# A change to a kernel

A Trainium2 kernel in raw Bass. Each change is traced through the code before it is run; then its result is given, and at the end why.

## The inputs

From the reference program:

~~~python
D_MODEL = 1024
BATCH = 1
SEQ = 256
DEPTH = 2
N_MEM = 256
BRANCH_WIDTH = 512
N_BRANCH = 3
MLA_HEADS = 8
MLA_NOPE = 64
MLA_ROPE = 32
MLA_QK = MLA_NOPE + MLA_ROPE
MLA_V = BRANCH_WIDTH // MLA_HEADS
Q_RANK = 384
KV_RANK = 256
ROPE_THETA = 10000.0
Q_BLOCK = 128
SG_CHUNK = 128
SG_GROUPS = 4
SG_WIDTH = BRANCH_WIDTH
X_HEADS = 4
X_HEAD_DIM = BRANCH_WIDTH // X_HEADS
D_FF = 2688
N_EXPERTS = 8
TOP_K = 2
D_FF_EXPERT = 3584
N_DENSE = (DEPTH + 1) // 2
N_MOE = DEPTH // 2
EPS = 1e-6
P_DQ = Q_RANK
P_DKV = KV_RANK
P_KR = MLA_ROPE
P_SG = 2 * SG_WIDTH
P_XQ = X_HEADS * X_HEAD_DIM
P_GATE = N_BRANCH * D_MODEL
P_TOTAL = P_DQ + P_DKV + P_KR + P_SG + P_XQ + P_GATE
SPLITS = [P_DQ, P_DQ + P_DKV, P_DQ + P_DKV + P_KR, P_DQ + P_DKV + P_KR + P_SG,
          P_DQ + P_DKV + P_KR + P_SG + P_XQ]
kernel_name = 'hybrid_mla_sgmlp_mem_moe_encoder'
~~~

The reference program's inputs, by name, type and shape:

~~~text
x: float32 [1, 256, 1024]
mem: float32 [1, 256, 1024]
positions: int32 [1, 256]
g_mix: float32 [2, 1024]
w_in: float32 [2, 1024, 5280]
g_q: float32 [2, 384]
g_kv: float32 [2, 256]
w_uq: float32 [2, 384, 768]
w_uk: float32 [2, 256, 512]
w_uv: float32 [2, 256, 512]
g_sg: float32 [2, 512]
w_s: float32 [2, 4, 128, 128]
b_s: float32 [2, 4, 128]
g_mem: float32 [1024]
w_mkv: float32 [2, 1024, 1024]
w_br: float32 [2, 3, 512, 1024]
b_gate: float32 [2, 3, 1024]
w_out: float32 [2, 1024, 1024]
g_ffn: float32 [2, 1024]
dense_w1: float32 [1, 1024, 2688]
dense_w3: float32 [1, 1024, 2688]
dense_w2: float32 [1, 2688, 1024]
w_router: float32 [1, 1024, 8]
moe_w1: float32 [1, 8, 1024, 3584]
moe_w3: float32 [1, 8, 1024, 3584]
moe_w2: float32 [1, 8, 3584, 1024]
g_final: float32 [1024]
~~~

## The kernel

This version passes the check below. Parts that the changes do not touch are left out, as marked.

~~~python
from contextlib import ExitStack
import numpy as np
import concourse.bass as bass
from concourse import mybir
F32 = mybir.dt.float32
F32R = mybir.dt.float32r
I32 = mybir.dt.int32
U32 = mybir.dt.uint32
ALU = mybir.AluOpType
ACT = mybir.ActivationFunctionType
AX_X = mybir.AxisListType.X
P = 128
CAP = 128
# ... lines 14 to 19 stand in the diff
EPS = 1e-6
TWO_PI = 6.283185307179586
# ... lines 22 to 24 left out
def plan_psum(depth, heads, x_heads, fcd, nblk):
    groups, used, turn = {}, [0] * 8, [0]
    def take(name, bank=None, among=(0, 1, 2, 3, 6, 7)):
        if bank is None:
            bank = among[turn[0] % len(among)]
# ... lines 30 to 39 stand in the diff
            take(("mv", l, t))
        for n in range(4):
            take(("nT", 3 * l + 1, n))
        for name in ("cq", "ckv", "sv", "su", "qx"):
            for t in range(2):
                take((name, l, t))
# ... lines 46 to 55 stand in the diff
            if step[0] != "O":
                take((step[0], l) + step[1:])
# ... lines 58 to 99 left out
def mixer_steps(heads, x_heads):
    steps = []
    fill = [(n, d) for n in (1, 2) for d in range(8)]
# ... lines 103 to 122 left out
def build(nc, x, mem, positions, g_mix, w_in, g_q, g_kv, w_uq, w_uk, w_uv, g_sg, w_s, b_s, g_mem,
          w_mkv, w_br, b_gate, w_out, g_ffn, dense_w1, dense_w3, dense_w2, w_router, moe_w1, moe_w3,
          moe_w2, g_final, out):
    DEPTH, D, PT = w_in.shape
    SEQ = x.shape[1]
    QR, KVR = g_q.shape[1], g_kv.shape[1]
    SG = g_sg.shape[1]
    G = w_s.shape[1]
    NBR, BW = w_br.shape[1], w_br.shape[2]
    NOPE, ROPE, H, XH = 64, 32, 8, 4
    QK = NOPE + ROPE
    FD, FE, NE = dense_w1.shape[2], moe_w1.shape[3], moe_w1.shape[1]
    T, KD = SEQ // P, D // P
    KB = BW // P
    FCD, FCM = FD // P, FE // P
    BD, BM = 2, 4
    ND, NM = -(-FCD // BD), FCM // BM
# ... lines 140 to 144 left out
    JOBS = NE * (-(-SEQ // CAP))
# ... lines 146 to 148 left out
    with ExitStack() as ctx:
        def sb(name, shape, dt=F32):
            return ctx.enter_context(nc.sbuf_tensor(name, shape, dt))
        def sem(name):
            return ctx.enter_context(nc.semaphore(name))
# ... lines 154 to 160 left out
        hn = sb("hn", [P, T, D])
        hT = [sb(f"hT_{i}", [P, KD, SEQ], F32R) for i in ("hi", "lo")]
        mT = [sb(f"mT_{i}", [P, KD, SEQ], F32R) for i in ("hi", "lo")]
        yT = [sb(f"yT_{i}", [P, 2, KB, SEQ], F32R) for i in ("hi", "lo")]
        cqkv = sb("cqkv", [P, T, QR + KVR + ROPE])
        cT = sb("cT", [P, 5, SEQ])
        sgv = sb("sgv", [P, T * SG])
        qxT = sb("qxT", [P, XH, SEQ])
        mkT = sb("mkT", [P, XH, SEQ])
        mv = sb("mv", [P, T, BW])
        pbuf = sb("pbuf", [P, T * D])
        ident = sb("ident", [P, P])
        lower = sb("lower", [P, P])
# ... lines 174 to 181 stand in the diff
        pos_f = sb("pos_f", [P, T])
        cos_t = sb("cos_t", [P, T, ROPE // 2])
        sin_t = sb("sin_t", [P, T, ROPE // 2])
        sumsq = sb("sumsq", [P, 12])
        rin = sb("rin", [P, 10])
# ... lines 187 to 193 left out
        wrt = sb("wrt", [P, KD, NE])
# ... lines 195 to 209 left out
        v_sb = scratch[:, 3072:3072 + T * BW].rearrange("p (t c) -> p t c", t=T)
# ... lines 211 to 220 left out
        sv = sgv[:, :].rearrange("p (t c) -> p t c", t=T)
        bs_row = hn[:, 0, 0:G * P]
        ws_raw = hn[:, 1, 0:G * P].rearrange("p (g j) -> p g j", g=G)
        wsT = hn[:, 1, G * P:].rearrange("p (g j) -> p g j", g=G)
        sig = cT[:, 0:2, :]
        ang = qxT[:, 0, 0:4 * T * ROPE // 2].rearrange("p (n t r) -> p n t r", n=4, t=T)
# ... lines 227 to 232 stand in the diff
        silu_m = junk.rearrange("p (n s) -> p n s", n=2)
# ... lines 234 to 251 stand in the diff
        router_in = sem("router_in")
        gf_in = sem("gf_in")
        stored = sem("stored")
        raw_in = [sem(f"raw_in{i}") for i in range(RAW)]
        hi_ready = sem("hi_ready")
        lo_ready = sem("lo_ready")
        pool_step = sem("pool_step")
        consts = sem("consts")
# ... lines 260 to 268 left out
        vn_ready = sem("vn_ready")
# ... lines 270 to 276 left out
        silu_ready = sem("silu_ready")
        gap_ready = sem("gap_ready")
# ... lines 279 to 284 stand in the diff
        y_final = sem("y_final")
        def rows(w, c0, c1, r0=0, r1=None):
            r1 = w.shape[0] if r1 is None else r1
            return w[r0:r1, c0:c1].rearrange("(k p) c -> p k c", p=P)
        pieces, nth_piece = [], {}
        turn = 0
        def piece(key, slots, *parts, split=True, slot=None):
            nonlocal turn
            n_split = sum(1 for p in pieces if p[3] is not None)
            if slot is None:
                slot = turn % slots
                turn += 1
            nth_piece[key] = len(pieces)
            pieces.append((key, slot, parts, n_split if split else None))
        for l in range(DEPTH):
# ... lines 300 to 327 left out
            if l % 2 == 0:
                j = l // 2
                for b in range(ND + 1):
                    if b < ND:
                        z = min((b + 1) * BD * P, FD)
                        for name, w in (("w1", dense_w1), ("w3", dense_w3)):
                            piece((name, l, b), RAW, rows(w[j], b * BD * P, z))
                    if b:
# ... lines 336 to 341 stand in the diff
            if b:
                e_pieces += [("w2", b - 1, 0), ("w2", b - 1, 1)]
        e_pieces += [("w2", NM - 1, 0), ("w2", NM - 1, 1)]
# ... lines 345 to 351 stand in the diff
        def floats(n):
            return sum(src.shape[1] * src.shape[2] for src in pieces[n][2])
# ... lines 354 to 357 left out
        def full(eng, name, j=0):
            reached(eng, name, j)
            return banks[groups[name].bank]
        def read(eng, name, j=0):
            g = groups[name]
            eng.wait_ge(bank_free[g.bank], g.use + g.per * j)
        def free(ins, name):
            ins.then_inc(bank_free[groups[name].bank], 1)
# ... lines 366 to 373 left out
        def room(name, after=0):
            limit = marks[name][0] + after
            for m, n in enumerate(split_order):
                key, slot = pieces[n][:2]
                old = [("piece",) + pieces[split_order[m - SPLIT]][0]] if m >= SPLIT else []
                for q in range(n - 1, -1, -1):
                    if pieces[q][1] == slot:
                        if pieces[q][3] is None:
                            old.append(pieces[q][0])
                        break
                if slot >= MIX_RAW:
                    old.append(("o", key[1], T - 1))
                if any(marks[o][0] >= limit for o in old):
                    return m
# ... lines 388 to 407 stand in the diff
                           allow_small_or_imprecise_dtypes=True).then_inc(consts, 1)
            nc.gpsimd.iota(iota_e[:, :], pattern=[[1, NE]], base=0, channel_multiplier=0,
                           allow_small_or_imprecise_dtypes=True).then_inc(consts, 1)
            nc.gpsimd.memset(rank[:, :, :], -1.0).then_inc(consts, 1)
            nc.gpsimd.memset(comb[:, :, :], 0.0).then_inc(consts, 1)
        N_CONST = 6
        @block.tensor
        def _(pe):
            count, recording = 0, True
            def mark(ins, *names):
                nonlocal count
                count += 1
                ins.then_inc(products, 1)
                if recording:
                    for name in names:
                        marks[name] = [count, 0]
            def claim(name, j=0):
                g = groups[name]
                if g.use > 1:
                    pe.wait_ge(bank_free[g.bank], g.use - 1 + g.per * j)
                return banks[g.bank]
            def acc(bank, lhs, rhs, n):
                for k in range(n):
                    ins = nc.tensor.matmul(bank, lhs(k), rhs(k), start=(k == 0), stop=(k == n - 1))
                return ins
# ... lines 433 to 440 left out
            def weight(key, k):
                n = nth_piece[key]
                m = pieces[n][3]
                pe.wait_ge(lo_ready, m + 1)
                size = floats(n)
                return [w[:, m % SPLIT, 0:size].rearrange("p (k c) -> p k c", k=k) for w in (whi, wlo)]
            def raw_weight(key):
                n = nth_piece[key]
                raw_wait(pe, n)
                return raw[:, pieces[n][1], :]
# ... lines 451 to 459 stand in the diff
                    for t in range(T):
                        a = c * SEQ + t * P
                        ins = nc.tensor.transpose(b[:, a:a + P], src[:, t, tok(2 * n + c)], ident[:, :])
# ... lines 463 to 474 left out
            for l in range(DEPTH):
# ... lines 476 to 492 left out
                def transposed(name, src, norm=None):
                    for n in range(2):
                        w = weight((name, l, n), KD)
                        b = claim((name, l, n))
                        for c in range(2):
                            ins = acc3(b[:, c * SEQ:(c + 1) * SEQ], lambda a, k: w[a][:, k, tok(c)],
                                       lambda a, k: src[a][:, k, :], range(KD), True, True,
                                       None if n or c else norm)
# ... lines 501 to 506 stand in the diff
                token_major("cq", hT, 3 * l + 1)
                token_major("ckv", hT)
                token_major("sv", hT)
# ... lines 510 to 515 left out
                mark(ins, ("wsT", l))
                for t in range(T):
                    read(pe, ("ckv", l, t))
# ... lines 519 to 524 stand in the diff
                    w = raw_weight(("uq", l, n))[:, 0:3 * 384].rearrange("p (k c) -> p k c", k=3)
                    for t in range(T):
                        b = claim(("q", l, t, n))
# ... lines 528 to 530 left out
                for i, name in enumerate(("k", "v")):
                    for t in range(T):
# ... lines 533 to 545 stand in the diff
                    b = claim(name)
                    ins = acc3(b[:, 0:SEQ], lambda a, k: wg[a][:, k, tok(d % 2)], lambda a, k: hT[a][:, k, :],
                               range(KD), True, True)
# ... lines 549 to 561 left out
                for step in steps:
# ... lines 563 to 597 left out
                    elif kind in ("qT", "kT"):
# ... lines 599 to 601 left out
                        src = q_sb if kind == "qT" else k_sb
# ... lines 603 to 635 left out
                for n in range(2):
                    for k in range(2):
                        if n == 0:
                            pe.wait_ge(merged, KD * l + KD // 2 * (k + 1))
# ... lines 640 to 651 left out
                if l % 2 == 0:
                    def up(b_):
                        w1, w3 = weight(("w1", l, b_), KD), weight(("w3", l, b_), KD)
                        last = min(BD, FCD - b_ * BD) - 1
# ... lines 656 to 667 left out
                    def down(b_):
                        m = min(BD, FCD - b_ * BD)
                        w2 = weight(("w2", l, b_), m)
# ... lines 671 to 689 left out
            pe.wait_ge(router_in, 16)
# ... lines 691 to 699 left out
            pe.wait_ge(consts, N_CONST)
# ... lines 701 to 705 left out
            nc.tensor.matmul(b[:, 2 * NE:3 * NE], ones[:, :], mask[:, 0, :], start=True, stop=False)
            ins = nc.tensor.matmul(b[:, 2 * NE:3 * NE], ones[:, :], mask[:, 1, :], start=False, stop=True)
            mark(ins, ("rank", l))
# ... lines 709 to 716 stand in the diff
            def job(j):
                def e_weight(kind, b_, half):
                    i = e_at[kind, b_, half]
                    pe.wait_ge(lo_ready, E0 + i + 1 + PER_E * j)
# ... lines 721 to 735 left out
                def down(b_):
                    read(pe, ("eT", b_), j)
                    for half in range(2):
                        w = e_weight("w2", b_, half)
                        for n in range(2):
                            if b_ == 0 and half == 0:
                                claim(("ey", n), j)
                            last = b_ == NM - 1 and half == 1
# ... lines 744 to 751 left out
                for b_ in range(NM):
# ... lines 753 to 755 left out
                    up("w3", "e3", b_)
# ... lines 757 to 763 stand in the diff
                pe.wait_ge(sel_ready, j + 2)
# ... lines 765 to 768 left out
                read(pe, ("selT", 0), j)
                for n in range(2):
# ... lines 771 to 778 stand in the diff
                job(j)
# ... lines 780 to 788 left out
        def _(sp):
            last_in = {}
            def wait_slot(slot, scratch):
                if slot in last_in:
                    old = pieces[last_in[slot]]
                    if old[3] is None:
                        reached(sp, old[0])
                    else:
# ... lines 797 to 803 stand in the diff
                wait_slot(slot, key[1] if slot >= MIX_RAW and n_split is not None else None)
                offset = 0
                for src in parts:
                    chunks, width = src.shape[1], src.shape[2]
                    dst = raw[:, slot, offset:offset + chunks * width].rearrange("p (k c) -> p k c", k=chunks)
# ... lines 809 to 857 stand in the diff
                nonlocal n_hi
                for m in range(n_hi, m_end):
                    n = split_order[m]
                    raw_wait(act, n)
                    if m >= SPLIT:
                        reached(act, ("piece",) + pieces[split_order[m - SPLIT]][0])
                    nc.scalar.activation(whi[:, m % SPLIT, 0:floats(n)], raw[:, pieces[n][1], 0:floats(n)],
                                         ACT.Copy).then_inc(hi_ready, 1)
                n_hi = max(n_hi, m_end)
# ... lines 867 to 877 left out
            def norm_hi(i, dst, gain):
                for n in range(4):
                    b = full(act, ("nT", i, n))
                    for c in range(2):
                        k = 2 * n + c
                        ins = nc.scalar.activation(dst[0][:, k, :], b[:, c * SEQ:(c + 1) * SEQ], ACT.Copy,
                                                   scale=cols[:, gain + k:gain + k + 1])
                    ins.then_inc(hT_hi, 1)
# ... lines 886 to 898 stand in the diff
                        if l:
# ... lines 900 to 954 left out
                def unit_tanh(n, d):
# ... lines 956 to 962 left out
                    nc.scalar.activation(sig[:, u % 2, :], b[:, 0:SEQ], ACT.Tanh, scale=0.5,
                                         bias=half_gate[:, c:c + 1]).then_inc(tanh_ready, 1)
                own_squares()
                for step in steps:
# ... lines 967 to 987 left out
                    elif kind == "mo":
                        b = full(act, name)
                        nc.scalar.activation(yT[0][:, 1, step[1], :], b[:, 0:SEQ], ACT.Copy).then_inc(y_hi, 1)
# ... lines 991 to 997 left out
                for n in range(2):
                    hi_parts(room(("oT", l, n)))
                    b = full(act, ("oT", l, n))
                    nc.scalar.activation(yT[0][:, 0, 2 * n:2 * n + 2, :].rearrange("p h s -> p (h s)"), b[:, :],
                                         ACT.Copy).then_inc(y_hi, 1)
# ... lines 1003 to 1012 left out
                hi_parts(room(("out", l, 1, 1), 1))
# ... lines 1014 to 1020 stand in the diff
                            norm_hi(3 * l + 3, mT, c_of["mem"])
                        hi_parts(room(("up", l, c)))
# ... lines 1023 to 1028 stand in the diff
            def rows_T(name, n, j):
                b = full(act, name, j)
                for c in range(4):
                    ins = nc.scalar.activation(hselT[0][:, n, c * CAP:(c + 1) * CAP], b[:, c * CAP:(c + 1) * CAP],
                                               ACT.Copy, scale=cols[:, gain + 4 * n + c:gain + 4 * n + c + 1])
                ins.then_inc(rows_hi, 1)
# ... lines 1035 to 1041 stand in the diff
                        act.wait_ge(raw_in[i % RAW], 16 * (PER_E // RAW) * j + (e_base[i % RAW] + 16 * (i // RAW + 1)))
                        reached(act, ("e_piece",) + e_pieces[i - SPLIT], j if i >= SPLIT else j - 1)
                        nc.scalar.activation(whi[:, (E0 + i) % SPLIT, :], raw[:, i % RAW, :],
                                             ACT.Copy).then_inc(hi_ready, 1)
                    n_hi = max(n_hi, i_end)
                def hidden_hi(b_):
                    hi_parts(job_room(("eT", b_)))
                    b = full(act, ("eT", b_), j)
                    nc.scalar.activation(gated_m[0][:, b_ % 2, :], b[:, :], ACT.Copy).then_inc(g_hi, 1)
                for b_ in range(NM):
# ... lines 1052 to 1060 left out
                    else:
                        hi_parts(job_room(("selT", 0)))
# ... lines 1063 to 1075 stand in the diff
            overflow = act.value_load(more[0:1, 0:1], min_val=0, max_val=1)
            with act.If(overflow > 0):
# ... lines 1078 to 1083 left out
        def _(dve):
# ... lines 1085 to 1106 left out
            n_lo = 0
            def lo_parts(m_end):
                nonlocal n_lo
                for m in range(n_lo, m_end):
                    n = split_order[m]
                    size = floats(n)
                    dve.wait_ge(hi_ready, m + 1)
                    V.tensor_tensor(wlo[:, m % SPLIT, 0:size], raw[:, pieces[n][1], 0:size],
                                    whi[:, m % SPLIT, 0:size].bitcast(F32), ALU.subtract).then_inc(lo_ready, 1)
                n_lo = max(n_lo, m_end)
# ... lines 1117 to 1124 stand in the diff
                    b = full(dve, ("nT", i, n))
                    dve.wait_ge(hT_hi, 4 * i + n + 1)
                    for c in range(2):
                        k = 2 * n + c
                        ins = V.scalar_tensor_tensor(out=dst[1][:, k, :], in0=b[:, c * SEQ:(c + 1) * SEQ],
# ... lines 1130 to 1146 stand in the diff
            for t in range(T):
                link(V.tensor_scalar(ang[:, 0, t, :], inv_freq[:, :], pos_f[:, t:t + 1], None, ALU.mult))
# ... lines 1149 to 1167 left out
            for l in range(DEPTH):
# ... lines 1169 to 1195 left out
                V.tensor_copy(nr[:, 0, 0:4], rin[:, 0:4]).then_inc(lat_inv, 1)
# ... lines 1197 to 1200 left out
                for t in range(T):
                    V.tensor_scalar(sv[:, t, :], sv[:, t, :], rin[:, 4 + t:5 + t], None,
                                    ALU.mult).then_inc(vn_ready, 1)
# ... lines 1204 to 1209 left out
                for n in range(3):
                    lo_parts(room(("cT", l, n)))
                    b = full(dve, ("cT", l, n))
                    for c in range(2 if n < 2 else 1):
                        k = 2 * n + c
# ... lines 1215 to 1224 stand in the diff
                for t in range(T):
                    lo_parts(room(("sg", l, t)))
# ... lines 1227 to 1233 left out
                for t in range(T):
                    read(dve, ("sg", l, t))
                    u = uT[:, :, t * P:(t + 1) * P]
# ... lines 1237 to 1242 stand in the diff
                    for t in range(T):
                        shape = [P, heads, h2]
# ... lines 1245 to 1259 left out
                def unit_merge(n, d):
# ... lines 1261 to 1273 left out
                    if n == 0:
                        link(V.tensor_copy(mT[0][:, d, :], mixT[:, d, :]))
                        V.tensor_tensor(mT[1][:, d, :], mixT[:, d, :], mT[0][:, d, :].bitcast(F32),
                                        ALU.subtract).then_inc(merged, 1)
                for step in steps:
# ... lines 1279 to 1282 left out
                    if kind in ("ms", "as"):
# ... lines 1284 to 1288 left out
                        V.tensor_scalar(nmax[:, nth % 2, :], rmax[:, nth % 2, :], -(XS if kind == "ms" else QS), None,
                                        ALU.mult).then_inc(max_ready, 1)
# ... lines 1291 to 1330 left out
                for n in range(2):
# ... lines 1332 to 1334 left out
                    part = [v[:, 0, 2 * n:2 * n + 2, :].rearrange("p h s -> p (h s)") for v in yT]
# ... lines 1336 to 1349 left out
                lo_parts(room(("out", l, 1, 1), 1))
                norm_lo(3 * l + 2, hT, c_of["ffn"] + l * KD)
# ... lines 1352 to 1359 stand in the diff
                        lo_parts(room(("up", l, c)))
                        dve.wait_ge(silu_ready, c + 1)
                        b = banks[groups["up", l, c].bank]
                        g = g32_d[:, c % 2, :]
                        part = [v[:, c // BD % 2, c % BD, :] for v in gated_d]
# ... lines 1365 to 1370 stand in the diff
            read(dve, ("logits", l))
            for t in range(T):
# ... lines 1373 to 1375 left out
            V.tensor_tensor(gap[:, 0, :], top_v[:, :, 1], top_v[:, :, 0], ALU.subtract).then_inc(gap_ready, 1)
            dve.wait_ge(consts, N_CONST)
# ... lines 1378 to 1403 left out
            V.tensor_scalar(more[:, :], most[:, 0:1], float(CAP), None, ALU.is_gt).then_inc(flag_ready, 1)
# ... lines 1405 to 1409 left out
            def rows_T(name, n, j, nth):
                b = full(dve, name, j)
                dve.wait_ge(rows_hi, nth)
                for c in range(4):
                    part = [v[:, n, c * CAP:(c + 1) * CAP] for v in hselT]
# ... lines 1415 to 1420 left out
            select(0)
# ... lines 1422 to 1428 stand in the diff
                        s = (E0 + i) % SPLIT
                        dve.wait_ge(hi_ready, PER_E * j + (E0 + i + 1))
                        V.tensor_tensor(wlo[:, s, :], raw[:, i % RAW, :], whi[:, s, :].bitcast(F32),
                                        ALU.subtract).then_inc(lo_ready, 1)
                    n_lo = max(n_lo, i_end)
                def hidden_lo(b_):
                    lo_parts(job_room(("eT", b_)))
                    b = full(dve, ("eT", b_), j)
                    dve.wait_ge(g_hi, NM * j + (b_ + 1))
                    free(V.tensor_tensor(gated_m[1][:, b_ % 2, :], b[:, :], gated_m[0][:, b_ % 2, :].bitcast(F32),
                                         ALU.subtract), ("eT", b_))
                for b_ in range(NM):
# ... lines 1441 to 1447 left out
                    if b_ == 1:
                        full(dve, ("selT", 0), j)
                        V.tensor_copy(cur[:, 0, :], rank[:, :, bass.ds(j + 1, 1)].rearrange("p t o -> p (t o)")).then_inc(cur_ready, 1)
# ... lines 1451 to 1463 stand in the diff
                        read(dve, name, j - 1)
                        b = full(dve, name, j)
# ... lines 1466 to 1471 stand in the diff
            overflow = dve.value_load(more[0:1, 0:1], min_val=0, max_val=1)
# ... lines 1473 to 1476 left out
            for t in range(T):
                row_scale(-1, t)
                V.scalar_tensor_tensor(out=hn[:, t, :], in0=x_sb[:, t, :], scalar=rin[:, 6 + t:7 + t], in1=gf_row,
                                       op0=ALU.mult, op1=ALU.mult).then_inc(y_final, 1)
# ... lines 1481 to 1495 left out
~~~

## The check

Each version is built for the chip and then run in the instruction-level simulator with its race detector on. The run must end, and the outputs must be finite and agree with the reference within bounds. A version can fail by a data race, a semaphore race, a deadlock, NaN or inf, wrong values, a read of memory that it has not written, or a refusal by the build. The simulator fills memory that was never written with NaN and refuses most reads of bytes that still belong to an earlier tile.

## Change 1, to the kernel above

~~~diff
--- before.py
+++ after.py
@@ -14,6 +14,7 @@
 RAW = 7
 MIX_RAW = 3
 SPLIT = 3
+EARLY = 2
 MEM_AT = 6
 SLOT = 2048
 HALF = 512
@@ -30,10 +31,11 @@
             turn[0] += 1
         used[bank] += 1
         groups[name] = Group(bank, used[bank])
+    take("mem_gain")
+    for n in range(4):
+        take(("nT", 0, n))
     take("vecs")
     for l in range(depth):
-        for n in range(4 if l == 0 else 0):
-            take(("nT", 3 * l, n))
         for n in range(2):
             take(("mk", l, n))
         for t in range(2):
@@ -46,10 +48,12 @@
         take(("wsT", l))
         for n in range(3):
             take(("cT", l, n))
+        for t in range(2):
+            take(("sg", l, t))
         for n in range(2):
             for t in range(2):
                 take(("q", l, t, n))
-        for name in ("k", "v", "sg"):
+        for name in ("k", "v"):
             for t in range(2):
                 take((name, l, t))
         for step in mixer_steps(heads, x_heads):
@@ -174,8 +178,8 @@
         ones = sb("ones", [P, P])
         iota_cap = sb("iota_cap", [P, CAP])
         iota_e = sb("iota_e", [P, NE])
-        n_vec = 2 * DEPTH * KD + KD + DEPTH * (3 + 2 + G) + DEPTH * NBR * KD
-        cols = sb("cols", [P, n_vec])
+        n_vec = 2 * DEPTH * KD + DEPTH * (3 + 2 + G) + DEPTH * NBR * KD
+        cols = sb("cols", [P, n_vec + KD])
         half_gate = sb("half_gate", [P, DEPTH * NBR * KD])
         inv_freq = sb("inv_freq", [P, ROPE // 2])
         pos_i = sb("pos_i", [P, T], I32)
@@ -227,6 +231,7 @@
         kr = cT[:, 2, 0:T * ROPE].rearrange("p (t o d) -> p t o d", t=T, o=1)
         gated_tmp = sgv[:, 0:2 * SEQ].rearrange("p (n s) -> p n s", n=2)
         vec_rows = sgv[0:n_vec, 0:P]
+        gain_rows = cqkv[0:KD, 0, 0:P]
         silu_d = junk.rearrange("p (n s) -> p n s", n=4)
         g32_d = pT_flat[:, 0:2 * SEQ].rearrange("p (n s) -> p n s", n=2)
         gated_d = [v[:, :, 0:BD, :] for v in yT]
@@ -234,18 +239,22 @@
         g32_m = pT_flat.rearrange("p (n s) -> p n s", n=2)
         gated_m = [v[:, :, 0:2, :].rearrange("p n a s -> p n (a s)") for v in yT]
         hselT = [v[:, :, 2:4, :].rearrange("p n a s -> p n (a s)") for v in yT]
-        y_sb = qxT[:, :, :].rearrange("p k s -> p (k s)")
-        sel = sgv[:, 0:T * CAP].rearrange("p (t s) -> p t s", t=T)
-        selT = sgv[:, T * CAP:2 * T * CAP].rearrange("p (t s) -> p t s", t=T)
+        hT_flat = [v[:, :, :].rearrange("p k s -> p (k s)") for v in hT]
+        y_part = [v[:, 0:D] for v in hT_flat]
+        sel = hT_flat[0][:, D:D + T * CAP].rearrange("p (t s) -> p t s", t=T)
+        selT = hT_flat[0][:, D + T * CAP:D + 2 * T * CAP].rearrange("p (t s) -> p t s", t=T)
+        hn_part = [v[:, :, :].rearrange("p k s -> p (k s)").rearrange("p (t c) -> p t c", t=T) for v in mT]
         gf_row = mkT[:, :, :].rearrange("p k s -> p (k s)")
         at, c_of = 0, {}
-        for name, n in (("mix", DEPTH * KD), ("ffn", DEPTH * KD), ("mem", KD), ("q", DEPTH * 3),
+        for name, n in (("mix", DEPTH * KD), ("ffn", DEPTH * KD), ("q", DEPTH * 3),
                         ("kv", DEPTH * 2), ("sg", DEPTH * G), ("gate", DEPTH * NBR * KD)):
             c_of[name] = at
             at += n
+        c_of["mem"] = n_vec
+        gain_in = sem("gain_in")
         vecs_in = sem("vecs_in")
         x_in = sem("x_in")
-        mem_in = sem("mem_in")
+        mem_in = [sem(f"mem_in{t}") for t in range(T)]
         ws_in = sem("ws_in")
         row_in = sem("row_in")
         pos_in = sem("pos_in")
@@ -279,6 +288,9 @@
         gap_exp = sem("gap_exp")
         mask_ready = sem("mask_ready")
         flag_ready = sem("flag_ready")
+        ey_hi = sem("ey_hi")
+        hn_hi = sem("hn_hi")
+        hn_lo = sem("hn_lo")
         y_hi = sem("y_hi")
         cur_ready = sem("cur_ready")
         sel_ready = sem("sel_ready")
@@ -336,6 +348,14 @@
                         piece(("w2", l, b - 1), RAW,
                               rows(dense_w2[j], 0, D, (b - 1) * BD * P, min(b * BD * P, FD)))
         E0 = sum(1 for p in pieces if p[3] is not None)
+        def e_source(kind, b, half, e, shift=0):
+            if kind == "w2":
+                r0 = (b * BM + half * BM // 2) * P
+                src = moe_w2[0, shift:, :, :][e, r0:r0 + BM // 2 * P, :]
+            else:
+                w = moe_w1 if kind == "w1" else moe_w3
+                src = w[0, shift:, :, :][e, half * D // 2:(half + 1) * D // 2, b * BM * P:(b + 1) * BM * P]
+            return src.rearrange("(k p) c -> p k c", p=P)
         e_pieces = []
         for b in range(NM):
             e_pieces += [("w1", b, 0), ("w1", b, 1), ("w3", b, 0), ("w3", b, 1)]
@@ -345,7 +365,9 @@
         PER_E = len(e_pieces)
         assert PER_E % RAW == 0 and PER_E % SPLIT == 0
         e_at = {key: i for i, key in enumerate(e_pieces)}
-        e_base = [16 * sum(len(p[2]) for p in pieces if p[1] == s) for s in range(RAW)]
+        for i in range(EARLY):
+            piece(("e", i), RAW, e_source(*e_pieces[i], 0))
+        e_base = [16 * sum(len(p[2]) for p in pieces if p[1] == s and p[0][0] != "e") for s in range(RAW)]
         def raw_wait(eng, n):
             s = pieces[n][1]
             eng.wait_ge(raw_in[s], 16 * sum(len(p[2]) for p in pieces[:n + 1] if p[1] == s))
@@ -388,20 +410,30 @@
             return len(split_order)
         def job_room(name, after=0):
             limit = marks[name][0] + after
-            return sum(1 for i in range(PER_E)
+            return sum(1 for i in range(PER_E + EARLY)
                        if i < SPLIT or marks[("e_piece",) + e_pieces[i - SPLIT]][0] < limit)
         block = ctx.enter_context(nc.Block())
         @block.gpsimd
         def _(pool):
-            n = 0
-            for tile, value in ((ident, 0.0), (lower, 1.0), (ones, 1.0)):
-                nc.gpsimd.memset(tile[:, :], value).then_inc(pool_step, 1)
+            nc.gpsimd.memset(ident[:, :], 0.0).then_inc(pool_step, 1)
+            pool.wait_ge(pool_step, 1)
+            nc.gpsimd.affine_select(out=ident[:, :], in_=ident[:, :], compare_op=ALU.not_equal, fill=1.0,
+                                    base=0, pattern=[[-1, P]], channel_multiplier=1).then_inc(consts, 1)
+            for name, v in (("mix", g_mix), ("ffn", g_ffn), ("q", g_q), ("kv", g_kv), ("sg", g_sg)):
+                n = v.shape[0] * v.shape[1] // P
+                pool.dma_start(vec_rows[c_of[name]:c_of[name] + n, :],
+                               v.rearrange("l (k p) -> (l k) p", p=P)).then_inc(vecs_in, 16)
+            pool.dma_start(vec_rows[c_of["gate"]:n_vec, :],
+                           b_gate.rearrange("l n (k p) -> (l n k) p", p=P)).then_inc(vecs_in, 16)
+            pool.dma_start(pos_i[:, :], positions[0].rearrange("(t p) -> p t", p=P),
+                           allow_slow_non_contiguous=True).then_inc(pos_in, 16)
+            pool.dma_start(wrt[:, :, :], w_router[0].rearrange("(k p) e -> p k e", p=P)).then_inc(router_in, 16)
+            for tile in (lower, ones):
+                nc.gpsimd.memset(tile[:, :], 1.0).then_inc(pool_step, 1)
             for i in range(ROPE // 2):
                 f = np.float32(1.0) / np.power(np.float32(10000.0), np.float32(2 * i) / np.float32(ROPE))
                 nc.gpsimd.memset(inv_freq[:, i:i + 1], float(f)).then_inc(pool_step, 1)
             pool.wait_ge(pool_step, 3)
-            nc.gpsimd.affine_select(out=ident[:, :], in_=ident[:, :], compare_op=ALU.not_equal, fill=1.0,
-                                    base=0, pattern=[[-1, P]], channel_multiplier=1).then_inc(consts, 1)
             nc.gpsimd.affine_select(out=lower[:, :], in_=lower[:, :], compare_op=ALU.is_gt, fill=0.0,
                                     base=0, pattern=[[1, P]], channel_multiplier=-1).then_inc(consts, 1)
             nc.gpsimd.iota(iota_cap[:, :], pattern=[[1, CAP]], base=0, channel_multiplier=0,
@@ -451,9 +483,9 @@
             def tok(t):
                 return slice(t * P, (t + 1) * P)
             pe.wait_ge(consts, 1)
-            pe.wait_ge(vecs_in, 16 * 7)
-            b = claim("vecs")
-            mark(nc.tensor.transpose(b[:, 0:n_vec], vec_rows, ident[0:n_vec, 0:n_vec]), "vecs")
+            pe.wait_ge(gain_in, 16)
+            b = claim("mem_gain")
+            mark(nc.tensor.transpose(b[:, 0:KD], gain_rows, ident[0:KD, 0:KD]), "mem_gain")
             def transpose_rows(name, src, n):
                 b = claim(name)
                 for c in range(min(2, src.shape[2] // P - 2 * n)):
@@ -501,6 +533,9 @@
                         mark(ins, (name, l, n), ("piece", name, l, n))
                 if l == 0:
                     transpose_norm(0)
+                    pe.wait_ge(vecs_in, 16 * 6)
+                    b = claim("vecs")
+                    mark(nc.tensor.transpose(b[:, 0:n_vec], vec_rows, ident[0:n_vec, 0:n_vec]), "vecs")
                 transposed("mk", mT, 3 * l)
                 token_major("mv", mT)
                 transpose_norm(3 * l + 1)
@@ -519,6 +554,13 @@
                     read(pe, ("cq", l, t))
                 for n in range(3):
                     transpose_rows(("cT", l, n), cqkv[:, :, 0:QR + KVR], n)
+                pe.wait_ge(vn_ready, T * (l + 1))
+                read(pe, ("wsT", l))
+                for t in range(T):
+                    b = claim(("sg", l, t))
+                    for g in range(G):
+                        ins = nc.tensor.matmul(b[:, tok(g)], sv[:, t, tok(g)], wsT[:, g, :], start=True, stop=True)
+                    mark(ins, ("sg", l, t))
                 for n in range(3):
                     read(pe, ("cT", l, n))
                 for n in range(2):
@@ -533,13 +575,6 @@
                         b = claim((name, l, t))
                         ins = acc(b[:, :], lambda k: cT[:, 3 + k, tok(t)], lambda k: w[:, 2 * i + k, :], 2)
                         mark(ins, (name, l, t), *([("ukv", l)] if i and t else []))
-                pe.wait_ge(vn_ready, T * (l + 1))
-                read(pe, ("wsT", l))
-                for t in range(T):
-                    b = claim(("sg", l, t))
-                    for g in range(G):
-                        ins = nc.tensor.matmul(b[:, tok(g)], sv[:, t, tok(g)], wsT[:, g, :], start=True, stop=True)
-                    mark(ins, ("sg", l, t))
                 def unit(n, d):
                     name = ("unit", l, n, d)
                     wg = weight(("gate", l, n, d // 2), KD)
@@ -709,8 +744,12 @@
             def gather(name, n, j):
                 b = claim(name, j)
                 for c in range(4):
-                    ins = acc(b[:, c * CAP:(c + 1) * CAP], lambda t: hn[:, t, tok(4 * n + c)], lambda t: sel[:, t, :], T)
+                    for t in range(T):
+                        for a in range(2):
+                            ins = nc.tensor.matmul(b[:, c * CAP:(c + 1) * CAP], hn_part[a][:, t, tok(4 * n + c)],
+                                                   sel[:, t, :], start=(t + a == 0), stop=(t + a == T))
                 mark(ins, name)
+            pe.wait_ge(hn_lo, T)
             pe.wait_ge(sel_ready, 1)
             for n in range(2):
                 gather(("gather0", l, n), n, 0)
@@ -757,7 +796,7 @@
                     if b_ == 0:
                         b = claim(("selT", 0), j)
                         for t in range(T):
-                            ins = nc.tensor.transpose(b[:, tok(t)], sel[:, t, :], ident[:, :])
+                            ins = nc.tensor.transpose(b[:, tok(t)], sel[:, t, :].bitcast(F32), ident[:, :])
                         mark(ins, ("selT", 0))
                     if b_:
                         down(b_ - 1)
@@ -771,8 +810,9 @@
                     read(pe, ("ey", n), j)
                     for t in range(T):
                         b = claim(("scatter", 2 * n + t), j)
-                        ins = nc.tensor.matmul(b[:, :], selT[:, t, :], y_sb[:, n * HALF:(n + 1) * HALF],
-                                               start=True, stop=True)
+                        for a in range(2):
+                            ins = nc.tensor.matmul(b[:, :], selT[:, t, :], y_part[a][:, n * HALF:(n + 1) * HALF],
+                                                   start=(a == 0), stop=(a == 1))
                         mark(ins, ("scatter", 2 * n + t))
             before, names = count, set(marks)
             with pe.Fori(0, NE) as j:
@@ -797,7 +837,8 @@
                         sp.wait_ge(lo_ready, old[3] + 1)
                 if scratch is not None:
                     read(sp, ("o", scratch, T - 1))
-            sp.dma_start(hn[:, :, :], mem[0].rearrange("(t p) c -> p t c", p=P)).then_inc(mem_in, 16)
+            for t in range(T):
+                sp.dma_start(hn[:, t, :], mem[0, t * P:(t + 1) * P, :]).then_inc(mem_in[t], 16)
             for n, (key, slot, parts, n_split) in enumerate(pieces):
                 if n == MIX_RAW:
                     sp.dma_start(x_sb[:, :, :], x[0].rearrange("(t p) c -> p t c", p=P)).then_inc(x_in, 16)
@@ -809,49 +850,34 @@
                     sp.dma_start(dst, src).then_inc(raw_in[slot], 16)
                     offset += chunks * width
                 last_in[slot] = n
-            def job_loads(j, e, first_job):
-                for i, (kind, b, half) in enumerate(e_pieces):
+            def job_loads(j, e, last):
+                for i in range(EARLY, PER_E + EARLY):
                     slot = i % RAW
-                    if first_job and i < RAW:
-                        wait_slot(slot, DEPTH - 1 if slot >= MIX_RAW else None)
+                    sp.wait_ge(lo_ready, E0 + i - RAW + 1 + PER_E * j)
+                    if i < PER_E:
+                        src = e_source(*e_pieces[i], e)
                     else:
-                        sp.wait_ge(lo_ready, E0 + i - RAW + 1 + PER_E * j)
-                    if kind == "w2":
-                        r0 = (b * BM + half * BM // 2) * P
-                        src = moe_w2[0, e, r0:r0 + BM // 2 * P, :]
-                    else:
-                        src = (moe_w1 if kind == "w1" else moe_w3)[0, e, half * D // 2:(half + 1) * D // 2,
-                                                                  b * BM * P:(b + 1) * BM * P]
-                    src = src.rearrange("(k p) c -> p k c", p=P)
+                        src = e_source(*e_pieces[i - PER_E], 0 if last else e, 0 if last else 1)
                     dst = raw[:, slot, :].rearrange("p (k c) -> p k c", k=src.shape[1])
                     sp.dma_start(dst, src).then_inc(raw_in[slot], 16)
-            job_loads(0, 0, True)
-            with sp.Fori(1, NE) as e:
+            with sp.Fori(0, NE - 1) as e:
                 job_loads(e, e, False)
+            job_loads(NE - 1, NE - 1, True)
             read(sp, ("nT", 3 * DEPTH - 1, 3))
             sp.dma_start(gf_row, g_final.partition_broadcast(P)).then_inc(gf_in, 16)
             sp.wait_ge(flag_ready, 1)
             overflow = sp.value_load(more[0:1, 0:1], min_val=0, max_val=1)
             with sp.If(overflow > 0):
-                with sp.Fori(0, JOBS - NE) as e:
+                with sp.Fori(0, NE - 1) as e:
                     job_loads(e + NE, e, False)
+                job_loads(JOBS - 1, NE - 1, True)
             for t in range(T):
                 sp.wait_ge(y_final, t + 1)
                 sp.dma_start(out[0, t * P:(t + 1) * P, :], hn[:, t, :]).then_inc(stored, 16)
             sp.wait_ge(stored, 16 * T)
         @block.scalar
         def _(act):
-            act.dma_start(vec_rows[c_of["mem"]:c_of["mem"] + KD, :],
-                          g_mem.rearrange("(k p) -> k p", p=P)).then_inc(vecs_in, 16)
-            for name, v in (("mix", g_mix), ("ffn", g_ffn), ("q", g_q), ("kv", g_kv), ("sg", g_sg)):
-                n = v.shape[0] * v.shape[1] // P
-                act.dma_start(vec_rows[c_of[name]:c_of[name] + n, :],
-                              v.rearrange("l (k p) -> (l k) p", p=P)).then_inc(vecs_in, 16)
-            act.dma_start(vec_rows[c_of["gate"]:n_vec, :],
-                          b_gate.rearrange("l n (k p) -> (l n k) p", p=P)).then_inc(vecs_in, 16)
-            act.dma_start(pos_i[:, :], positions[0].rearrange("(t p) -> p t", p=P),
-                          allow_slow_non_contiguous=True).then_inc(pos_in, 16)
-            act.dma_start(wrt[:, :, :], w_router[0].rearrange("(k p) e -> p k e", p=P)).then_inc(router_in, 16)
+            act.dma_start(gain_rows, g_mem.rearrange("(k p) -> k p", p=P)).then_inc(gain_in, 16)
             n_sq = 0
             n_hi = 0
             def hi_parts(m_end):
@@ -886,13 +912,14 @@
             n_unit = 0
             for l in range(DEPTH):
                 if l == 0:
-                    act.wait_ge(mem_in, 16)
                     for t in range(T):
+                        act.wait_ge(mem_in[t], 16)
                         square(hn[:, t, :], D, 10 + t)
-                    read(act, "vecs")
+                    read(act, "mem_gain")
                     hi_parts(2)
                     norm_hi(0, mT, c_of["mem"])
                     hi_parts(SPLIT)
+                    read(act, "vecs")
                     act.wait_ge(x_in, 16)
                 for n in range(2):
                     for t in range(T):
@@ -1014,7 +1041,8 @@
                 norm_hi(3 * l + 2, hT, c_of["ffn"] + l * KD)
                 own_squares()
                 if l % 2 == 0:
-                    act.dma_start(hn[:, :, :], mem[0].rearrange("(t p) c -> p t c", p=P)).then_inc(mem_in, 16)
+                    for t in range(T):
+                        act.dma_start(hn[:, t, :], mem[0, t * P:(t + 1) * P, :]).then_inc(mem_in[t], 16)
                     for c in range(FCD):
                         if c == MEM_AT:
                             hi_parts(room(("nT", 3 * l + 3, 0)))
@@ -1023,6 +1051,8 @@
                         b = full(act, ("up", l, c))
                         nc.scalar.activation(silu_d[:, c % 4, :], b[:, 0:SEQ], ACT.Silu).then_inc(silu_ready, 1)
                     hi_parts(room(("y", l, 3), 1))
+            for t in range(T):
+                nc.scalar.activation(hn_part[0][:, t, :], hn[:, t, :], ACT.Copy).then_inc(hn_hi, 1)
             act.wait_ge(gap_ready, 1)
             nc.scalar.activation(gap[:, 1, :], gap[:, 0, :], ACT.Exp).then_inc(gap_exp, 1)
             gain = c_of["ffn"] + (DEPTH - 1) * KD
@@ -1035,7 +1065,7 @@
             for n in range(2):
                 rows_T(("gather0", DEPTH - 1, n), n, 0)
             def expert(j):
-                n_hi = 0
+                n_hi = EARLY
                 def hi_parts(i_end):
                     nonlocal n_hi
                     for i in range(n_hi, i_end):
@@ -1063,13 +1093,14 @@
                         b = full(act, ("selT", 0), j)
                         free(nc.scalar.activation(selT.rearrange("p t s -> p (t s)"), b[:, 0:T * P],
                                                   ACT.Copy), ("selT", 0))
-                for n in range(2):
-                    hi_parts(job_room(("gather", n)))
+                hidden_hi(NM - 1)
+                for n in range(2):
                     rows_T(("gather", n), n, j)
-                hidden_hi(NM - 1)
-                hi_parts(PER_E)
-                b = full(act, ("ey", 0), j)
-                free(nc.scalar.activation(y_sb[:, 0:HALF], b[:, :], ACT.Copy), ("ey", 0))
+                hi_parts(job_room(("ey", 0)))
+                for n in range(2):
+                    b = full(act, ("ey", n), j)
+                    nc.scalar.activation(y_part[0][:, n * HALF:(n + 1) * HALF], b[:, :], ACT.Copy).then_inc(ey_hi, 1)
+                hi_parts(PER_E + EARLY)
             with act.Fori(0, NE) as j:
                 expert(j)
             act.wait_ge(flag_ready, 1)
@@ -1117,8 +1148,9 @@
             def normalise(i, t):
                 row_scale(i, t)
                 V.tensor_scalar(hn[:, t, :], x_sb[:, t, :], rin[:, 6 + t:7 + t], None, ALU.mult).then_inc(hn_ready, 1)
-            def normalise_memory():
-                for t in range(T):
+            def normalise_memory(loads):
+                for t in range(T):
+                    dve.wait_ge(mem_in[t], 16 * loads)
                     V.tensor_scalar(hn[:, t, :], hn[:, t, :], rin[:, 8 + t:9 + t], None, ALU.mult).then_inc(hn_ready, 1)
             def norm_lo(i, dst, gain):
                 for n in range(4):
@@ -1130,17 +1162,20 @@
                                                      scalar=cols[:, gain + k:gain + k + 1],
                                                      in1=dst[0][:, k, :].bitcast(F32), op0=ALU.mult, op1=ALU.subtract)
                     free(ins, ("nT", i, n))
-            b = full(dve, "vecs")
-            V.tensor_copy(cols[:, :], b[:, 0:n_vec])
-            free(V.tensor_scalar(half_gate[:, :], b[:, c_of["gate"]:n_vec], 0.5, None, ALU.mult), "vecs")
-            read(dve, "vecs")
+            b = full(dve, "mem_gain")
+            free(V.tensor_copy(cols[:, n_vec:], b[:, 0:KD]), "mem_gain")
+            read(dve, "mem_gain")
             dve.wait_ge(squares, N_SQ[0])
             means(8, 10, sumsq[:, 10:12], D)
             inv_sqrt(8, 10)
-            normalise_memory()
+            normalise_memory(1)
             lo_parts(2)
             norm_lo(0, mT, c_of["mem"])
+            b = full(dve, "vecs")
+            V.tensor_copy(cols[:, 0:n_vec], b[:, 0:n_vec])
+            free(V.tensor_scalar(half_gate[:, :], b[:, c_of["gate"]:n_vec], 0.5, None, ALU.mult), "vecs")
             lo_parts(SPLIT)
+            read(dve, "vecs")
             dve.wait_ge(pos_in, 16)
             dve.wait_ge(pool_step, 3 + ROPE // 2)
             link(V.tensor_copy(pos_f[:, :], pos_i[:, :]))
@@ -1215,10 +1250,6 @@
                         g = c_of["q"] + l * 3 + k if k < 3 else c_of["kv"] + l * 2 + k - 3
                         ins = V.tensor_scalar(cT[:, k, :], b[:, c * SEQ:(c + 1) * SEQ], cols[:, g:g + 1], None, ALU.mult)
                     free(ins, ("cT", l, n))
-                for t in range(T):
-                    lo_parts(room(("v", l, t)))
-                    b = full(dve, ("v", l, t))
-                    free(V.tensor_scalar(v_sb[:, t, :], b[:, :], rin[:, 2 + t:3 + t], None, ALU.mult), ("v", l, t))
                 dve.wait_ge(row_in, 16 * (l + 1))
                 for n in range(2):
                     read(dve, ("su", l, n))
@@ -1237,6 +1268,10 @@
                     link(V.tensor_tensor(u, u, mixed[:, t, :].rearrange("p (g i) -> p g i", g=G), ALU.mult))
                 link(V.tensor_copy(yT[0][:, 0, :, :], uT))
                 V.tensor_tensor(yT[1][:, 0, :, :], uT, yT[0][:, 0, :, :].bitcast(F32), ALU.subtract).then_inc(yb_ready, 1)
+                for t in range(T):
+                    lo_parts(room(("v", l, t)))
+                    b = full(dve, ("v", l, t))
+                    free(V.tensor_scalar(v_sb[:, t, :], b[:, :], rin[:, 2 + t:3 + t], None, ALU.mult), ("v", l, t))
                 def rotate(dst, src, heads, ready):
                     h2 = ROPE // 2
                     tmp = sgv[:, :].rearrange("p (n t h r) -> p n t h r", n=4, t=T, h=H)[:, :, :, 0:heads, :]
@@ -1352,8 +1387,7 @@
                 if l % 2 == 0:
                     for c in range(FCD):
                         if c == MEM_AT - 2:
-                            dve.wait_ge(mem_in, 32)
-                            normalise_memory()
+                            normalise_memory(2)
                         if c == MEM_AT:
                             lo_parts(room(("nT", 3 * l + 3, 0)))
                             norm_lo(3 * l + 3, mT, c_of["mem"])
@@ -1365,6 +1399,10 @@
                         link(V.tensor_tensor(g, silu_d[:, c % 4, :], b[:, SEQ:2 * SEQ], ALU.mult))
                         link(V.tensor_copy(part[0], g))
                         free(V.tensor_tensor(part[1], g, part[0].bitcast(F32), ALU.subtract), ("up", l, c))
+            for t in range(T):
+                dve.wait_ge(hn_hi, t + 1)
+                V.tensor_tensor(hn_part[1][:, t, :], hn[:, t, :], hn_part[0][:, t, :].bitcast(F32),
+                                ALU.subtract).then_inc(hn_lo, 1)
             l = DEPTH - 1
             b = full(dve, ("logits", l))
             free(V.tensor_copy(logits[:, :, :].rearrange("p t e -> p (t e)"), b[:, 0:T * NE]), ("logits", l))
@@ -1422,7 +1460,7 @@
             for n in range(2):
                 rows_T(("gather0", l, n), n, 0, n + 1)
             def expert(j):
-                n_lo = 0
+                n_lo = EARLY
                 def lo_parts(i_end):
                     nonlocal n_lo
                     for i in range(n_lo, i_end):
@@ -1451,13 +1489,16 @@
                         V.tensor_copy(cur[:, 1, :], comb[:, :, bass.ds(j, 1)].rearrange("p t o -> p (t o)")).then_inc(cur_ready, 1)
                         dve.wait_ge(cur_ready, 2 * j + 3)
                         select(j + 1)
-                for n in range(2):
-                    lo_parts(job_room(("gather", n)))
+                hidden_lo(NM - 1)
+                for n in range(2):
                     rows_T(("gather", n), n, j, 2 * j + (n + 3))
-                hidden_lo(NM - 1)
-                lo_parts(PER_E)
-                b = full(dve, ("ey", 1), j)
-                free(V.tensor_copy(y_sb[:, HALF:D], b[:, :]), ("ey", 1))
+                lo_parts(job_room(("ey", 0)))
+                for n in range(2):
+                    b = full(dve, ("ey", n), j)
+                    dve.wait_ge(ey_hi, 2 * j + (n + 1))
+                    part = [v[:, n * HALF:(n + 1) * HALF] for v in y_part]
+                    free(V.tensor_tensor(part[1], b[:, :], part[0].bitcast(F32), ALU.subtract), ("ey", n))
+                lo_parts(job_room(("scatter", 0)))
                 for n in range(2):
                     for t in range(T):
                         name = ("scatter", 2 * n + t)
@@ -1466,6 +1507,7 @@
                         xs = x_sb[:, t, n * HALF:(n + 1) * HALF]
                         free(V.scalar_tensor_tensor(out=xs, in0=b[:, :], scalar=cur[:, 1, t:t + 1], in1=xs,
                                                     op0=ALU.mult, op1=ALU.add), name)
+                lo_parts(PER_E + EARLY)
             with dve.Fori(0, NE) as j:
                 expert(j)
             dve.wait_ge(flag_ready, 1)
~~~

### Trace

1. Hunks in order.
   - EARLY = 2.
   - PSUM plan: `mem_gain`, four nT0, then `vecs`; `sg` moves ahead of `q`.
   - `cols` is split as n_vec + KD; `gain_rows` lies in cqkv.
   - `y_part`, `sel`, `selT` move to hT; `hn_part` to mT.
   - `mem_in` becomes one semaphore per t. New semaphores: gain_in, ey_hi, hn_hi, hn_lo.
   - Two "e" pieces join `pieces`; e_base skips them; job_room runs to PER_E + EARLY.
   - Constant and vector loads move to Pool.
   - PE: mem_gain first, vecs later, sg before q, two-part gather and scatter.
   - SP: job_loads runs 2..43, with the next expert at the end.
   - ACT and DVE follow, with hidden before rows_T.

2. Vector table. n_vec = 2·2·8 + 2·(3+2+4) + 2·3·8 = 98. c_of runs mix 16, ffn 16, q 6, kv 4, sg 8, gate 48, ending at 98, and c_of["mem"] = 98. `cols` holds 106, as before, so SBUF does not grow there. Pool issues five loads plus gate, six in all, and PE waits `16 * 6`. All 98 rows are filled before the transpose of `vec_rows`.

3. Is `gain_rows` intact when it is read? `act.dma_start(gain_rows, ...)` increments gain_in by 16 and PE waits 16. cqkv gets latent data only from cq and ckv products, which PE issues later. Closed by PE order. sgv under `vec_rows` is likewise first rewritten from sv products, after the vecs transpose.

4. Pool order. The ident memset takes pool_step to 1, waited on, then affine_select takes consts to 1. `lower` and `ones` make 2 and 3, and 16 inv_freq memsets make 19; DVE waits 3 + 16. The consts are ident, lower, two iotas, rank, comb = 6 = N_CONST. The fill of ident is still the first increment, so `pe.wait_ge(consts, 1)` means ident.

5. Opening chain: can it cycle? PE does mem_gain, transpose_norm(0), vecs, mk. DVE copies mem_gain and frees it, waits squares, normalises each t after mem_in[t] ≥ 16, then norm_lo(0), then vecs. ACT waits `read(act, "mem_gain")` before norm_hi(0), and vecs only afterwards. No engine waits on vecs ahead of the nT0 work. The second memory load raises each mem_in[t] to 32, matching `16 * loads` with loads = 2; one load per semaphore is in flight at a time.

6. sg before q. With six rotating banks the order is c0 c1 c2 s0 s1 q0, then q1 on c0's bank, q2, q3, k0 on s0's, k1 on s1's, v0 on q0's, v1 on q1's. k0 needs sg freed by DVE. DVE now handles sg before v, matching PE, where the old order would have waited on v first. vn_ready is raised before cT on DVE. rotate overwrites sgv only after DVE has read sg, so PE's reads of `sv` are finished. The copy of wsT and the storage of `mixed` are in left-out lines; not judged.

7. Early pieces. NM = 7, PER_E = 4 + 6·6 + 2 = 42, divisible by 7 and 3. The expert code reads `raw[:, i % RAW, :]`, and slot 0's count assumes e0 went there: i = 7 wants e_base + 32. So `turn % 7` must be 0 when e0 is placed. The layer's pieces are left out. The printed dense part gives 11·2 + 11 = 33 turns. Plausible counts of 36 per layer give 72 + 33 = 105 = 15·7, a slot of 0, but this is not proven by the printed lines.

8. First-job loads. i = 2..6 now wait lo_ready ≥ E0 + i − 6 in place of wait_slot. That covers split piece E0 + i − 7, the former occupant if the last seven split pieces rotate through all seven slots. The former code's test `slot >= MIX_RAW and n_split is not None` shows that split pieces do use the upper slots. For slots 3 to 6 the attention scratch must also be dead; the splits of the tail pieces wait for PE's use of the split pieces three before them, and those already sit behind oT in PE order, so their splits imply it. The exact rotation is left out, so this remains a risk. `key[1]` as a layer for an "e" piece matters only at slots 3 and above, and e0, e1 would be at 0 and 1.

9. Split counters. `hi_parts(room(("out", l, 1, 1), 1))` in layer 1 has limit one above the last out mark, so room passes the two early pieces, whose predecessors are out pieces. ACT and DVE both make this call. expert then starts at 2, waiting hi_ready at E0 + 3 for j = 0. For i = 42 at j = 0, slot 0 needs 16·7: e0, i = 7, 14, 21, 28, 35, then 42, which is seven loads. Job 1, i = 2 in SP waits E0 + 2 − 6 + 42 = E0 + 38, the lo part of i = 37, slot 2's occupant. The last job fetches expert 0 again; ACT and DVE consume it. In the overflow pass j continues at NE, so the counts continue too.

10. hn_part. ACT copies hn into mT[0] after norm_hi(3l+2), whose nT waits follow the out matmuls in PE order, so mT's last readers are done and hn is normalised. DVE waits hn_hi t + 1, writes mT[1], increments hn_lo; PE waits T. In the gather start holds at t + a = 0 only, and stop at t + a = 2 = T only for t = 1, a = 1: one group of four. Both operands are F32R.

11. hT reuse. hT has 8·256 = 2048 columns: y_part 0..1023, sel 1024..1279, selT 1280..1535. DVE writes sel after logits is complete, and those products end the FFN use of hT. The transpose takes `sel[...].bitcast(F32)` with an F32 ident. ACT writes selT in job j after `full(("selT", 0), j)`, which PE issues after the scatters of job j − 1. Closed for y_part by the ey wait in the same way.

12. ey. ACT writes y_part[0] and raises ey_hi; DVE waits 2j + n + 1, subtracts, and alone frees the bank once. PE's `read(("ey", n), j)` therefore covers both halves, and the two engines do not read one bank together, which matters because the Trainium skill's PSUM page makes even read against read a collision.

13. Job tail. ACT and DVE both do hidden(NM−1) before rows_T. Gather needs no weight, so PE can write it into its banks while they wait on eT. A cycle would need eT's claim to share gather's bank; that bank plan is left out. job_room(("ey", 0)) lists only pieces whose predecessor is consumed before ey, so the splits of 40..43 do not wait on ey. DVE finishes 42 and 43 after the scatters at latest, before job j + 1's first use.

14. Weighing. No printed line yields a fault. The riskiest access is SP's unguarded-looking load of i = 2..6 in the first job, covered by `sp.wait_ge(lo_ready, E0 + i - RAW + 1 + PER_E * j)` if the rotation is as step 7 estimates; a wrong slot would show as a hang or a data race. The forecast is that the version passes.

Verdict before the run: it passes the check (chance of passing: 73 in 100).

### Result

The version passed the check.

## Why change 1 passed

A near version failed with a semaphore race:

~~~text
SemaphoreRace: Activation (I-8039) waits for semaphore $112 mem_in >= 16, which can be met by SP (I-7030) (incremented it to 16) and also by SP (I-7031) (incremented it to 32): on hardware the wait may pass after either.
~~~

From that version to this one (the hunks that bear on the fault; 4 others are left out):

~~~diff
--- before.py
+++ after.py
@@ -255,5 +255,5 @@
         vecs_in = sem("vecs_in")
         x_in = sem("x_in")
-        mem_in = sem("mem_in")
+        mem_in = [sem(f"mem_in{t}") for t in range(T)]
         ws_in = sem("ws_in")
         row_in = sem("row_in")
@@ -839,5 +839,5 @@
                     read(sp, ("o", scratch, T - 1))
             for t in range(T):
-                sp.dma_start(hn[:, t, :], mem[0, t * P:(t + 1) * P, :]).then_inc(mem_in, 16)
+                sp.dma_start(hn[:, t, :], mem[0, t * P:(t + 1) * P, :]).then_inc(mem_in[t], 16)
             for n, (key, slot, parts, n_split) in enumerate(pieces):
                 if n == MIX_RAW:
@@ -911,5 +914,5 @@
                 if l == 0:
                     for t in range(T):
-                        act.wait_ge(mem_in, 16 * (t + 1))
+                        act.wait_ge(mem_in[t], 16)
                         square(hn[:, t, :], D, 10 + t)
                     read(act, "mem_gain")
@@ -1040,5 +1043,5 @@
                 if l % 2 == 0:
                     for t in range(T):
-                        act.dma_start(hn[:, t, :], mem[0, t * P:(t + 1) * P, :]).then_inc(mem_in, 16)
+                        act.dma_start(hn[:, t, :], mem[0, t * P:(t + 1) * P, :]).then_inc(mem_in[t], 16)
                     for c in range(FCD):
                         if c == MEM_AT:
@@ -1146,6 +1149,7 @@
                 row_scale(i, t)
                 V.tensor_scalar(hn[:, t, :], x_sb[:, t, :], rin[:, 6 + t:7 + t], None, ALU.mult).then_inc(hn_ready, 1)
-            def normalise_memory():
-                for t in range(T):
+            def normalise_memory(loads):
+                for t in range(T):
+                    dve.wait_ge(mem_in[t], 16 * loads)
                     V.tensor_scalar(hn[:, t, :], hn[:, t, :], rin[:, 8 + t:9 + t], None, ALU.mult).then_inc(hn_ready, 1)
             def norm_lo(i, dst, gain):
@@ -1165,5 +1169,5 @@
             means(8, 10, sumsq[:, 10:12], D)
             inv_sqrt(8, 10)
-            normalise_memory()
+            normalise_memory(1)
             lo_parts(2)
             norm_lo(0, mT, c_of["mem"])
@@ -1384,6 +1388,5 @@
                     for c in range(FCD):
                         if c == MEM_AT - 2:
-                            dve.wait_ge(mem_in, 16 * 2 * T)
-                            normalise_memory()
+                            normalise_memory(2)
                         if c == MEM_AT:
                             lo_parts(room(("nT", 3 * l + 3, 0)))
~~~

The near version broke at the memory load, cut into T = 2 DMAs that are in flight together. The rule comes from the message and from the Trainium skill's DMA page: completion is not in issue order, and two DMAs in flight on one semaphore can fill each other's count.

In the near version both `sp.dma_start(hn[:, t, :], ...)` raised one `mem_in`. Activation's `act.wait_ge(mem_in, 16 * (t + 1))` asked for 16 at t = 0. The message says SP I-7030 or SP I-7031 could meet it, so squaring `hn[:, 0, :]` might start before all of the first half had landed.

Here `mem_in = [sem(f"mem_in{t}") for t in range(T)]` gives each half its own semaphore, and `act.wait_ge(mem_in[t], 16)` names the half about to be squared. Only the SP load can meet that 16: Activation issues the second load of `hn[:, t, :]` much later, after its own wait and after norms that depend on DVE's normalised rows. So DVE's `16 * loads` asks 16, then 32, each met by one load.

The original kernel shared `mem_in` safely, because each load was one DMA and the second was issued after Activation had waited for the first.

The trace in hindsight. Step 5 decided it: "one load per semaphore is in flight at a time". Its counts of 16 and 32 recount correctly.

One number is short. Step 9's "slot 0 needs 16·7" leaves out the base: the printed wait at j = 0, i = 42 is `e_base[0]` plus 112.

Steps 7, 8 and 13 leaned on left-out lines: the piece rotation ("36 per layer" is a guess), the former slot occupants and the gather and eT banks. The pass shows no fault there in the simulator; it does not confirm the guessed figure, and no chip run is shown. Step 14 ranked the first-job loads as riskiest, whereas the near run broke at `mem_in`.

To carry over. When one DMA is split into several in flight at once, check that each wait for a part names a semaphore only that part can raise at that time; a shared count does not say which part landed.
